# A change to a kernel

A Trainium2 kernel in raw Bass. Each change is traced through the code before it is run; then its result is given, and at the end why.

## The inputs

From the reference program:

~~~python
D_MODEL = 1024
BATCH = 1
SEQ = 256
DEPTH = 4
N_MIXERS = 3
MEM_LEN = 256
BLOCK = 128
ROPE_THETA = 10000.0
NEG = -1e30
LN_EPS = 1e-5
RMS_EPS = 1e-6
A_HEADS = 16
A_KV_HEADS = 4
A_HEAD_DIM = 64
A_WINDOW = 128
LRU_WIDTH = D_MODEL
LRU_BLOCKS = 4
LRU_BLOCK_W = LRU_WIDTH // LRU_BLOCKS
LRU_CONV = 4
LRU_C = 8.0
C_HEADS = 8
C_NOPE = 128
C_ROPE = 64
C_V = 128
C_Q_RANK = 384
C_KV_RANK = 256
X_HEADS = 4
X_HEAD_DIM = D_MODEL // X_HEADS
D_FF = 2816
FFN_CONV = 3
ALPHA = (2.0 * DEPTH) ** 0.25
BETA = (8.0 * DEPTH) ** -0.25
N_A = (DEPTH + 2) // 3
N_B = (DEPTH + 1) // 3
N_C = DEPTH // 3
DEPTH_2 = 2
HEAD_DIM = 64
N_HEADS_TOTAL = D_MODEL // HEAD_DIM
N_MEM_HEADS = 4
N_MIX_HEADS = N_HEADS_TOTAL - N_MEM_HEADS
D_MIX = N_MIX_HEADS * HEAD_DIM
D_MEMQ = N_MEM_HEADS * HEAD_DIM
MEM_TOKENS = 256
CONV_WIDTH = 3
Q_BLOCK = 128
DILATED_BRANCHES = ((128, 1), (512, 4), (2048, 16))
N_MIXERS_2 = 2
N_A_LAYERS = (DEPTH_2 + 1) // 2
N_B_LAYERS = DEPTH_2 // 2
NORM_EPS = 1e-6
def setup_inputs(seed=0):
    out = dict(first_inputs(seed))
    for name, value in second_inputs(seed + 1).items():
        if name != "x":
            out[name + "_2"] = value
    return out
def setup_inputs(seed=0):
    import zlib
    import numpy as np
    out = dict(_drawn_inputs(seed))
    spreads = {}
    factors = {'a_sinks': 4.158,
     'b_conv_b': 6.776,
     'b_b_rgate': 8.0,
     'b_b_igate': 8.0,
     'c_q_norm': 8.0,
     'c_kv_norm': 8.0,
     'f_conv_b': 8.0,
     'norm_mem_2': 4.576,
     'conv_b_2': 2.719}
    for name, (base, spread) in spreads.items():
        noise = np.random.default_rng([zlib.crc32(name.encode()), seed]).standard_normal(out[name].shape)
        drawn = base * np.exp(spread * noise) if base else spread * noise
        out[name] = __import__('jax').numpy.asarray(drawn.astype(out[name].dtype))
    for name, factor in factors.items():
        out[name] = (out[name] * factor).astype(out[name].dtype)
    return out
~~~

## The kernel

This version passes the check below. Parts that the changes do not touch are left out, as marked.

~~~python
from contextlib import ExitStack
import concourse.bass as bass
from concourse import mybir
F32 = mybir.dt.float32
F32R = mybir.dt.float32r
ACT = mybir.ActivationFunctionType
ALU = mybir.AluOpType
AX = mybir.AxisListType.X
P = 128
SEQ = 256
TB = SEQ // P
D = 1024
KT = D // P
# ... lines 14 to 33 left out
SIGNALS = (
# ... lines 35 to 60 left out
    "gate_conv", "conv", "prod", "hid",
# ... lines 62 to 260 left out
def narrow_sums(e, c, units=(0, 1, 2, 3)):
# ... lines 262 to 402 left out
class Sync(Engine):
# ... lines 404 to 462 left out
    def gate_weights(self, blk):
        for name in ("b_w_rgate", "b_w_igate"):
            self.unit_in(rows(self.t[name][0, blk]))
# ... lines 466 to 540 left out
class Tensor(Engine):
# ... lines 542 to 578 left out
        units = [self.take(KT, P) for _ in ks]
# ... lines 580 to 616 left out
        units = []
# ... lines 618 to 717 left out
    def recurrent_block(self):
# ... lines 719 to 725 left out
        def conv_tile(i):
# ... lines 727 to 729 left out
            self.free[k] = ("conv", self.tag, i)
        def turned_tile(i):
# ... lines 732 to 737 left out
            self.free[k] = ("conv", self.tag, i)
        def sigmoids(blk):
            self.h = (self.tag, blk)
            for q in range(2):
                k = SIGMOID_BANKS[blk][q]
# ... lines 743 to 747 left out
                self.used(ins, "made", self.tag, "sig", blk, q)
                self.free[k] = ("kept", self.tag, "sig", blk, q)
# ... lines 750 to 755 left out
        for blk in range(KT // 2):
            sigmoids(blk)
            if blk < 3:
                gate_products(blk)
# ... lines 760 to 947 left out
        units = []
# ... lines 949 to 976 left out
    def feed_forward(self, params, silu_half, memory):
        m = self.m
        def up_half(q, half):
# ... lines 980 to 983 left out
            self.free[k] = ("conv", self.tag, q)
        def turned_tile(q):
# ... lines 986 to 994 left out
            self.free[k] = ("conv", self.tag, q)
# ... lines 996 to 1019 left out
        units = [self.take(1, D) for _ in range(2)]
# ... lines 1021 to 1104 left out
    def units(self, n=1):
        for _ in range(n):
            self.unit += 1
            last = min(self.unit - 1 + AHEAD, self.total - 1)
            if self.limit is not None:
                last = min(last, self.limit)
            while self.split_next <= last:
                self.split(self.split_next)
                self.split_next += 1
    def units_of(self, n):
        self.units(KT // (2 if n > 256 else 4 if n > P else KT))
class Scalar(Splitter):
# ... lines 1117 to 1144 left out
            self.wait_ge("made", self.tag, what, j)
            self.keep(self.copies(dst, m.pair(4 + (j // 2 + 1) % 4), j, 2), what, j, scale=scale)
    def project_tokens(self, what, ks, n, dst):
        self.units_of(n)
        self.wait_ge("made", self.tag, what)
        for b, k in enumerate(ks):
            self.keep([(dst(b), self.m.psum[:, k, 0:n])], what, b)
    def split_banks(self, after, dst, tiles):
        for j in range(0, tiles, 2):
            nt = min(2, tiles - j)
            self.wait_ge("turned", self.tag, after, j)
            self.up(self.eng.copy(dst[0][:, j:j + nt, :], self.m.pair(4 + j // 2)[:, 0:nt, :]),
                    "x_hi", self.tag, after, j)
    def split_half(self, key, b, h):
        self.wait_ge("turned", key, b, h)
        self.up(self.eng.copy(self.m.xt[0][:, h * HALF:(h + 1) * HALF, b * P:(b + 1) * P],
                              self.m.quad(turn_bank(key, b, h))), "x_hi", key, b, h)
    def split_turned(self, key):
        for b in range(TB):
            for h in range(2):
                self.split_half(key, b, h)
    norm_to_features = split_turned
    def keep_first(self):
        for b in range(TB):
            self.units(2)
            self.wait_ge("made", self.tag, "first", b)
            self.keep([(self.m.n_tok[:, b, 0:BANK], self.m.psum[:, 6 + b, :])], "first", b)
    def turn_tokens(self, what, dst, tiles, ks, scale=None):
        for j in range(0, tiles, 2):
            nt = min(2, tiles - j)
            self.wait_ge("turned", self.tag, what, j)
            self.keep(self.copies(dst, self.m.pair(ks[j // 2])[:, 0:nt, :], j, nt), what + "_t", j, scale=scale)
    def start(self):
        self.eng = self.nc.scalar
        self.pt_read = [None, None]
    def memory_keys_values(self):
        m = self.m
        self.split_turned(("start", None))
        self.project_features("k", KT, m.mem_kt)
        for c in range(2):
            self.project_tokens(f"v{c}", (4 + 2 * c, 5 + 2 * c), BANK, lambda b: m.mem_v[:, b, c * BANK:(c + 1) * BANK])
    def turn_params(self):
        for i, (_, r, at) in enumerate(self.m.par_turns):
            self.wait_ge("turned", "par", i)
            self.up(self.eng.copy(self.m.par[:, at:at + r], self.m.psum[:, i % 4, 0:r]), "kept", "par", i)
        self.wait_ge("kept", "par", len(self.m.par_turns) - 1)
    def first_features(self):
        self.split_turned(("first", None))
    def sliding_start(self, j):
        m = self.m
        kw = A_KV * HD
        self.units_of(BANK)
        self.units_of(kw)
        self.turn_tokens("q0", m.qt[:, 0:4, :], 4, (0, 1), SLIDING.scale)
        self.wait_ge("vec", self.tag, "zeroed")
        self.turn_tokens("k", lambda i: m.kt[:, i, :], A_KV, (2, 3))
        self.project_tokens("v", (6, 7), kw, lambda b: m.v[:, b, 0:kw])
    def query_half(self, c):
        self.units(2)
    def keep_query_half(self):
        self.turn_tokens("q1", self.m.qt[:, 4:8, :], 4, (0, 1), SLIDING.scale)
    def recurrent_block(self):
        m = self.m
        lru = lambda off, n=1: m.cols("lru", off, n)
        conv_b, b_r, b_i = (LRU_TAPS * KT + q * KT for q in range(3))
        gate, u = m.qt, m.kt
        r = m.v[:].rearrange("p b (j n) -> p (b j) n", n=SEQ)
        ig = m.e[:].rearrange("p a b (c n) -> p (a b c) n", n=SEQ)
        th = m.pt[:].rearrange("p a b (c n) -> p (a b c) n", n=SEQ)
        pos, neg = (m.small[:, q, 0:KT] for q in (6, 7))
        halves = [slice(0, KT // 2), slice(KT // 2, KT)]
        def base(i):
            self.wait_ge("made", self.tag, "u", i)
            self.up(self.eng.activation(u[:, i, :], m.psum[:, CONV_BANKS[i], 0:SEQ], ACT.Identity,
                                        scale=lru((LRU_TAPS - 1) * KT + i), bias=lru(conv_b + i)),
                    "base", self.tag, i)
        def hidden(blk):
            if blk > 0:
                self.wait_ge("made", self.tag, "sig", blk - 1, 1)
            self.wait_ge("conv", self.tag, 2 * blk + 1)
# ... lines 1225 to 1231 stand in the diff
                ins = self.eng.activation(dst[:, jt, :], m.pair(SIGMOID_BANKS[blk][q])[:, a, :], ACT.Sigmoid,
                                          bias=lru(bias + jt))
            self.up(ins, "kept", self.tag, "sig", blk, q)
        def tanhs(q):
            h = halves[q]
            self.wait_ge("kept", self.tag, "sig", 2 * q + 1, 1)
            self.wait_ge("vec", "rates")
            for j in range(h.start, h.stop):
                ins = self.eng.activation(th[:, j, :], r[:, j, :], ACT.Tanh, scale=pos[:, j:j + 1])
            self.up(ins, "act", self.tag, "tanh", q)
        def decays(q):
            h = halves[q]
            self.wait_ge("act", self.tag, "tanh", q)
            for j in range(h.start, h.stop):
                ins = self.eng.activation(r[:, j, :], r[:, j, :], ACT.Exp, scale=neg[:, j:j + 1])
            self.up(ins, "act", self.tag, "decays", q)
            self.wait_ge("act", self.tag, "decays", q)
            self.wait_ge("pool", self.tag, "gated_in", q)
            self.up(self.eng.activation(u[:, h, :], r[:, h, :], ACT.Square), "exps", self.tag, q)
        def gated(j):
            self.wait_ge("made", self.tag, "gate", j)
            self.up(self.eng.activation(gate[:, 2 * j:2 * j + 2, :], m.pair(j), ACT.Gelu_apprx_tanh),
                    "kept", self.tag, "gate", j)
        def high(j):
            self.wait_ge("prod", self.tag, "gated", j)
            self.wait_ge("made", self.tag, "gate", KT // 2 - 1)
            self.up(self.eng.copy(m.xt[0][:, 2 * j:2 * j + 2, :], u[:, 2 * j:2 * j + 2, :]),
                    "x_hi", self.tag, "out", 2 * j)
        self.keep_first()
        self.units()
        for i in (4, 0, 1):
            base(i)
        self.units()
        base(2)
        base(3)
        hidden(0)
        self.units()
        base(5)
        self.units()
        base(6)
# ... lines 1272 to 1298 stand in the diff
    def rms(self, what, src, width, col):
        squares = self.m.e[:].rearrange("p a b n -> p (a b n)")
        for b in range(TB):
            ins = self.eng.activation(squares[:, b * D:b * D + width], src(b), ACT.Square, scale=width ** -0.5,
                                      accum_out=self.m.norm[:, col + b:col + b + 1])
        self.up(ins, "squared", self.tag, what)
    def latent_start(self):
        m = self.m
        c_kv = C_KVR + C_ROPE
        lat = lambda c0, n: (lambda b: m.tok[:, b, c0:c0 + n])
        self.project_tokens("ckv", (6, 7), c_kv, lat(C_QR, c_kv))
        self.wait_ge("kept", self.tag, "ckv", 1)
        self.rms("ckv", lat(C_QR, C_KVR), C_KVR, 12)
        self.units(3)
        self.split_banks("ckv", m.hid, 2)
        self.wait_ge("vec", self.tag, "zeroed")
        self.wait_ge("turned", self.tag, "kr", 0)
        self.keep(self.copies(lambda i: m.krt[:, i, :], m.psum[:, 5:6, 0:SEQ], 0, 1), "kr_t", 0)
        self.units(1)
        self.wait_ge("made", self.tag, "cq")
        for b in range(TB):
            self.keep([(m.tok[:, b, 0:C_QR], m.psum[:, 2 + b, 0:C_QR])], "cq", b)
        self.wait_ge("kept", self.tag, "cq", 1)
        self.wait_ge("squared", self.tag, "ckv")
        self.rms("cq", lat(0, C_QR), C_QR, 8)
        for g in range(2):
            self.latent_keys(g)
            self.keep_latent_keys(g)
        self.split_banks("cq", m.xt, 3)
        self.units(2)
        for g in range(2):
            self.latent_query(g)
            self.keep_latent_query(g)
        self.turn_tokens("qr", m.qrt, C_HEADS // 2, (0, 1), LATENT.scale)
    def latent_keys(self, g):
        self.units()
    latent_query = latent_keys
    def keep_latent_keys(self, g):
        m = self.m
        ks = (2, 3) if g == 1 else (0, 1)
        self.wait_ge("made", self.tag, "k", g)
        self.keep([(m.kt[:, 2 * g:2 * g + 2, :], m.pair(ks[0]))], "k", g)
        self.wait_ge("made", self.tag, "v", g)
        self.keep([(m.v[:, :, g * 2 * C_V:(g + 1) * 2 * C_V], m.pair(ks[1]))], "v", g)
    def keep_latent_query(self, g):
        self.wait_ge("made", self.tag, "q", g)
        self.keep([(self.m.qt[:, 2 * g:2 * g + 2, :], self.m.pair(4 + g))], "q", g, scale=LATENT.scale)
    def cross_start(self, l):
        self.keep_first()
    def cross_query(self, j, a):
        self.units()
    def keep_cross_queries(self):
        for j in range(2):
            self.keep_cross_query(j)
    def keep_cross_query(self, j):
        self.wait_ge("made", self.tag, "q", j)
        self.keep([(self.m.qt[:, 2 * j:2 * j + 2, :], self.m.pair((4, 6, 0, 1)[j]))], "q", j)
    def output(self, group):
        self.wait_ge("valued", self.tag, group.g)
        src = self.m.pair(group.value_bank())[:, 0:group.of.tiles, :]
        self.up(self.eng.copy(self.m.xt[0][:, group.ts, :], src), "x_hi", self.tag, "out", group.tile0)
    def exponentials(self, group):
        m, a, s = self.m, group.of, group.g % 2
        keys = KEYS[a.mask]
        nm, sm = (m.stat[:, s, q, 0:a.per * TB] for q in (1, 2))
        self.wait_ge("shift", self.tag, group.g)
        if a.sink:
            es = m.small[:, s, 0:a.per * TB]
            self.eng.activation(es, es, ACT.Exp)
        for i in range(a.per):
            src = m.e[:, s, i, :] if a.mask else m.psum[:, group.score_bank(i), :]
            for b in range(TB):
                ins = self.eng.activation(
                    m.e[:, s, i, keys[b]], src[:, keys[b]], ACT.Exp,
                    bias=nm[:, TB * i + b:TB * i + b + 1], scale=1.0 if a.mask else a.scale,
                    accum_out=sm[:, TB * i + b:TB * i + b + 1])
        self.up(ins, "exps", self.tag, group.g)
    def probabilities(self, group):
        m, s, width = self.m, group.g % 2, WIDTH[group.of.mask]
        for i, h in enumerate(group.heads):
# ... lines 1379 to 1516 left out
class Vector(Splitter):
# ... lines 1518 to 1586 left out
    def rotated_block(self, what, k, n, half, b):
        dst = self.m.tok[:, b, half * BANK:half * BANK + n].rearrange("p (h d) -> p h d", d=HD)
        self.wait_ge("made", self.tag, what)
        self.up(self.rope(self.m.psum[:, k, 0:n], n // HD, b, dst), "rotated", self.tag, what, b)
        self.wait_ge("rotated", self.tag, what, b)
        self.call("rotated", self.made["rotated"], "rotated", self.tag, what)
    def sliding_start(self, j):
        m = self.m
        self.zero_padding(m.kt, self.tag, "zeroed")
        sink = m.qrt[:, 0, 0:A_HEADS * TB].rearrange("p (h b) -> p h b", b=TB)
        self.wait_ge("small_in", self.tag)
        self.step(self.eng.tensor_copy(sink, m.small[:, 4, 0:A_HEADS].unsqueeze(2).broadcast_to(
            [P, A_HEADS, TB])), self.tag, "sink")
        kw = A_KV * HD
        self.units_of(BANK)
        self.rotated_tokens("q0", (6, 7), BANK, 1)
        self.units_of(kw)
        self.wait_ge("made", self.tag, "k")
        for b in range(TB):
            keys = m.tok[:, b, 0:2 * kw].rearrange("p (h c d) -> p h c d", c=2, d=HD)
            self.after(self.step(self.rope(m.psum[:, 4 + b, 0:kw], A_KV, b, keys[:, :, 0, :])))
            self.up(self.eng.tensor_copy(keys[:, :, 1, :], keys[:, :, 0, :]), "rotated", self.tag, "k", b)
        self.call("rotated", self.made["rotated"], "rotated", self.tag, "k")
        self.units_of(kw)
    def query_half(self, c):
        self.units(2)
        if c == 1:
            self.wait_ge("turned", self.tag, "k", 2)
            self.rotated_block("q1", 0, BANK, 0, 0)
    def rotate_query_half(self):
        self.rotated_block("q1", 1, BANK, 0, 1)
    def recurrent_block(self):
        m = self.m
        lru = lambda off, n=1: m.cols("lru", off, n)
        gate, u = m.qt, m.kt
        r = m.v[:].rearrange("p b (j n) -> p (b j) n", n=SEQ)
        ig = m.e[:].rearrange("p a b (c n) -> p (a b c) n", n=SEQ)
        th = m.pt[:].rearrange("p a b (c n) -> p (a b c) n", n=SEQ)
        halves = [slice(0, KT // 2), slice(KT // 2, KT)]
        def conv(i):
            out = m.psum[:, CONV_BANKS[i], 0:SEQ]
            self.wait_ge("base", self.tag, i)
            for d in range(1, LRU_TAPS):
                ins = self.eng.scalar_tensor_tensor(
                    u[:, i, d:SEQ], out[:, 0:SEQ - d], lru((LRU_TAPS - 1 - d) * KT + i), u[:, i, d:SEQ],
                    ALU.mult, ALU.add)
                if d < LRU_TAPS - 1:
                    self.after(self.step(ins))
            self.up(ins, "conv", self.tag, i)
        def hidden(blk):
            self.low(m.hid[1][:], u[:, 2 * blk:2 * blk + 2, :], m.hid[0][:], self.tag, blk, 0, 1)
            self.call("ready", self.made["ready"], "ready", (self.tag, blk), "hid")
        def states(q):
            h = halves[q]
            self.wait_ge("act", self.tag, "root", q)
            self.after(self.step(self.eng.tensor_tensor(th[:, h, :], th[:, h, :], ig[:, h, :], ALU.mult)))
            for j in range(h.start, h.stop):
                n = self.step(self.eng.tensor_tensor_scan(u[:, j, :], r[:, j, :], th[:, j, :], 0.0,
                                                          ALU.mult, ALU.add))
            self.after(n)
        def decays(q):
            h = halves[q]
            self.wait_ge("exps", self.tag, q)
            self.up(self.eng.scalar_tensor_tensor(th[:, h, :], u[:, h, :], 1.0, th[:, h, :], ALU.add, ALU.mult),
                    "prod", self.tag, "one_minus", q)
        def gated(j):
            pair = slice(2 * j, 2 * j + 2)
            self.wait_ge("kept", self.tag, "gate", j)
            self.up(self.eng.tensor_tensor(u[:, pair, :], u[:, pair, :], gate[:, pair, :], ALU.mult),
                    "prod", self.tag, "gated", j)
        def lowered(j):
            pair = slice(2 * j, 2 * j + 2)
            self.wait_ge("prod", self.tag, "gated", j)
            self.low(m.xt[1][:, pair, :], u[:, pair, :], m.xt[0][:, pair, :], self.tag, "out", 2 * j, 2)
        self.units(KT // 2)
        conv(0)
        conv(1)
        self.units()
        hidden(0)
        conv(2)
# ... lines 1667 to 1692 stand in the diff
        lowered(2)
        lowered(3)
    def rates_start(self):
        ab = self.m.small[:, 0, 0:KT]
        lm = self.m.cols("lru", LRU_TAPS * KT + 3 * KT, KT)
        self.step(self.eng.scalar_tensor_tensor(ab, lm, -1.0, lm, ALU.mult, ALU.max), "rates", "abs")
    def rates(self):
        ab, sp, w8, pos, neg = (self.m.small[:, q, 0:KT] for q in (0, 1, 5, 6, 7))
        lm = self.m.cols("lru", LRU_TAPS * KT + 3 * KT, KT)
        self.wait_ge("act", "rates", "exp")
        self.after(self.log1p(ab, sp, w8))
        self.after(self.step(self.eng.tensor_scalar(pos, lm, -1.0, 0.0, ALU.mult, ALU.max)))
        self.after(self.step(self.eng.tensor_tensor(sp, sp, pos, ALU.add)))
        self.step(self.eng.tensor_scalar(pos, sp, LRU_C, None, ALU.mult))
        self.step(self.eng.tensor_scalar(neg, sp, -LRU_C, None, ALU.mult), "rates")
    def log1p(self, e, s, w):
        self.after(self.step(self.eng.tensor_scalar(w, e, 2.0, None, ALU.add)))
        self.after(self.step(self.eng.reciprocal(w, w)))
        self.after(self.step(self.eng.tensor_tensor(s, e, w, ALU.mult)))
        self.after(self.step(self.eng.tensor_tensor(w, s, s, ALU.mult)))
        self.after(self.step(self.eng.tensor_scalar(e, w, 1.0 / 15, None, ALU.mult)))
        for c in (13, 11, 9, 7, 5, 3):
            self.after(self.step(self.eng.scalar_tensor_tensor(e, e, 1.0 / c, w, ALU.add, ALU.mult)))
        self.after(self.step(self.eng.scalar_tensor_tensor(s, e, 1.0, s, ALU.add, ALU.mult)))
        return self.step(self.eng.tensor_scalar(s, s, 2.0, None, ALU.mult))
    def rms(self, what, src, dst, col, gain):
        for b in range(TB):
            self.wait_ge("rstd", self.tag, what)
            n = self.up(self.eng.scalar_tensor_tensor(dst(b), src(b), self.m.norm[:, col + 2 + b:col + 3 + b], gain,
                                                      ALU.mult, ALU.mult), "normed", self.tag, what, b, 0)
            self.call("normed", n, "normed", self.tag, what, b, 1)
    def latent_start(self):
        m = self.m
        lat = lambda c0, n: (lambda b: m.tok[:, b, c0:c0 + n])
        dst = lambda c0, n: (lambda b: m.n_tok[:, b, c0:c0 + n])
        self.zero_padding(m.krt, self.tag, "zeroed")
        self.units_of(C_KVR + C_ROPE)
        gain = m.third_row
        self.wait_ge("rows_in", self.tag, "latent")
        self.rms("ckv", lat(C_QR, C_KVR), dst(C_QR, C_KVR), 12, gain[:, C_QR:C_QR + C_KVR])
        kr = m.tok[:, :, 768:896].rearrange("p b (c d) -> p b c d", c=2)
        for b in range(TB):
            self.after(self.step(self.rope(m.tok[:, b, C_QR + C_KVR:C_QR + C_KVR + C_ROPE], 1, b, kr[:, b, 0:1, :])))
            self.up(self.eng.tensor_copy(kr[:, b, 1, :], kr[:, b, 0, :]), "rotated", self.tag, "kr")
        self.units(3)
        self.split_banks("ckv", m.hid, 2)
        self.units(1)
        self.rms("cq", lat(0, C_QR), dst(0, C_QR), 8, gain[:, 0:C_QR])
        self.units(2)
        self.split_banks("cq", m.xt, 3)
        for g in range(2):
            self.units()
            self.wait_ge("made", self.tag, "qr", g)
            for b in range(TB):
                dst = m.tok[:, b, g * SEQ:(g + 1) * SEQ].rearrange("p (h d) -> p h d", h=4)
                self.up(self.rope(m.pair(6 + g)[:, b, :], 4, b, dst), "rotated", self.tag, "qr", g)
                self.wait_ge("rotated", self.tag, "qr", g)
        self.call("rotated", self.made["rotated"], "rotated", self.tag, "qr")
        self.units(2)
    def latent_keys(self, g):
        self.units()
    latent_query = latent_keys
    def cross_start(self, l):
        self.units(KT // 2)
    def cross_query(self, j, a):
        self.units()
    def output(self, group):
        hi, lo = self.m.xt
        self.low(lo[:, group.ts, :], self.m.pair(group.value_bank())[:, 0:group.of.tiles, :], hi[:, group.ts, :],
                 self.tag, "out", group.tile0, group.of.tiles)
    def shift(self, group):
        m, a, s = self.m, group.of, group.g % 2
        keys = KEYS[a.mask]
        n = a.per * TB
        mx, nm = (m.stat[:, s, q, 0:n] for q in (0, 1))
        sink = m.qrt[:, 0, group.g * n:(group.g + 1) * n]
        csum = m.norm[:, 8:8 + 2 * MIX_HEADS]
        if a.mask:
            self.wait_ge("mask_in", self.tag)
        if self.e_read[s] is not None:
# ... lines 1773 to 1908 left out
    def feed_forward(self, params, silu_half, memory):
        m = self.m
        col = lambda o: m.par[:, m.col[params] + o:m.col[params] + o + 1]
        def tile(q):
# ... lines 1913 to 1916 left out
            for d in range(1, TAPS):
                for half in (silu_half, 1 - silu_half):
# ... lines 1919 to 1926 left out
                    else:
                        self.up(ins, "gate_conv" if half == silu_half else "conv", self.tag, q)
            self.wait_ge("silu", self.tag, q)
            self.wait_ge("conv", self.tag, q)
# ... lines 1931 to 2012 left out
class Pool(Engine):
# ... lines 2014 to 2020 left out
        self.before, self.mask_read = ("x_in",), None
# ... lines 2022 to 2072 left out
    def recurrent_block(self):
        m = self.m
        ig = m.e[:].rearrange("p a b (c n) -> p (a b c) n", n=SEQ)
        for q in range(2):
            h = slice(q * KT // 2, (q + 1) * KT // 2)
            self.wait_ge("kept", self.tag, "sig", 2 * q + 1, 1)
            self.wait_ge("conv", self.tag, 4 * q + 3)
# ... lines 2080 to 2183 left out
~~~

## The check

Each version is built for the chip and then run in the instruction-level simulator with its race detector on. The run must end, and the outputs must be finite and agree with the reference within bounds. A version can fail by a data race, a semaphore race, a deadlock, NaN or inf, wrong values, a read of memory that it has not written, or a refusal by the build. The simulator fills memory that was never written with NaN and refuses most reads of bytes that still belong to an earlier tile.

## Change 1, to the kernel above

~~~diff
--- before.py
+++ after.py
@@ -1225,7 +1225,6 @@
             self.up(self.eng.copy(m.hid[0][:], u[:, 2 * blk:2 * blk + 2, :]), "x_hi", self.tag, blk, 0)
         def sigmoids(blk, q):
             dst, bias = ((r, b_r), (ig, b_i))[q]
-            self.units()
             self.wait_ge("made", self.tag, "sig", blk, q)
             for a in range(2):
                 jt = 2 * blk + a
@@ -1272,27 +1271,28 @@
         base(7)
         for blk in range(KT // 2):
             sigmoids(blk, 0)
-            self.units()
             if blk < KT // 2 - 1:
                 hidden(blk + 1)
             sigmoids(blk, 1)
+            if blk < KT // 2 - 1:
+                self.units(3)
             if blk == 2:
                 tanhs(0)
-        self.units()
         tanhs(1)
+        self.units(3)
         decays(0)
         self.units()
         decays(1)
-        self.units()
+        self.units(2)
         for q in range(2):
             self.wait_ge("prod", self.tag, "one_minus", q)
             self.up(self.eng.activation(th[:, halves[q], :], th[:, halves[q], :], ACT.Sqrt), "act", self.tag, "root", q)
         gated(0)
         gated(1)
+        high(0)
+        high(1)
         self.units()
         gated(2)
-        high(0)
-        high(1)
         gated(3)
         high(2)
         high(3)
@@ -1667,26 +1667,26 @@
         conv(3)
         self.units(2)
         conv(4)
-        self.units()
+        conv(5)
         hidden(1)
-        conv(5)
-        self.units(2)
+        self.units(3)
         conv(6)
         hidden(2)
         self.units(3)
         conv(7)
         hidden(3)
-        self.units(8)
+        self.units(3)
+        self.units(3)
         decays(0)
         self.units()
         decays(1)
-        self.units()
+        self.units(2)
         states(0)
         gated(0)
         gated(1)
-        self.units()
         lowered(0)
         lowered(1)
+        self.units()
         states(1)
         gated(2)
         gated(3)
~~~

### Trace

1. The diff, hunk by hunk.
 - Scalar `sigmoids`: one `self.units()` removed per call (8 calls).
 - Scalar tail: the loop's `units()` is replaced by `units(3)` when `blk < 3`. `units()` before `tanhs(1)` becomes `units(3)` after it, and `units()` after `decays(1)` becomes `units(2)`. `high(0)`, `high(1)` move ahead of the last `units()` and `gated(2)`. Touched: weight splits, `kept`, `x_hi`, `xt[0]`.
 - Vector: `units()` between `conv(4)` and `hidden(1)` goes and `conv(5)` precedes `hidden(1)`. `units(2)` becomes 3, 8 becomes 3+3, and 1 after `decays(1)` becomes 2. The last `units()` moves behind `lowered(0)`, `lowered(1)`. Touched: splits, `conv`, `hid[1]`, `xt[1]`.

2. Scalar unit count. Before the loop: `keep_first` 2+2, then four single calls, giving 8. Old loop: 3 per trip, 12, giving 20; then 1+1+1+1 = 24. New: 8, after blk 0 11, blk 1 14, blk 2 17, blk 3 adds none; then 3 → 20, 1 → 21, 2 → 23, 1 → 24. The totals agree.

3. Vector unit count. Old: 4+1+2 = 7, 8, 10, 13, 21, 22, 23, 24. New: 7, 10, 13, 16, 19, 20, 22, 23. Vector now leaves the block one call short of Scalar. Does a split get lost? `units` splits every index from `split_next` to `last = min(self.unit - 1 + AHEAD, self.total - 1)`. `split_next` is sequential, so no index is skipped or taken twice. A short count makes each later split come one call later. At the kernel's end the clamp to `total - 1` covers the last index whenever `AHEAD` is at least 1. The split's identity depends on the index, not on the call site. The open matter is lookahead.

4. Which unit each wait needs. A unit of `take(KT, P)` holds 1024 columns on 128 partitions. The 1024 by 1024 input weight takes 8 (0 to 7), each `gate_weights` block 2, the gate weight 8. The sum is 24, matching step 2. If Tensor takes two units for each `sigmoids(blk)` and then two for gate work, block by block, sig0 is 8,9; gate0 10,11; sig1 12,13; gate1 14,15; sig2 16,17; gate2 18,19; sig3 20,21; gate3 22,23. The Tensor bodies are left out, so this map is inferred from sizes and the printed loop.

5. What does the passing version say of `AHEAD`? Old Vector reaches `hidden(3)` at unit 13 and needs Scalar's `x_hi` for blk 3. Scalar's `hidden(3)` waits `"made", self.tag, "sig", 2, 1`, which under this map needs unit 17 split by both engines. Vector has split to 12+AHEAD, so under this map 12+AHEAD ≥ 17 would be needed and `AHEAD` would be at least 5.

6. Does new Scalar starve Tensor, under this map and at `AHEAD` 5? Trip 0: at 8, split to 7+5 = 12, needs 8 and 9. Trip 1: at 11, to 15, needs 12 and 13. Trip 2: at 14, to 18, needs 16 and 17. Trip 3: at 17, to 21, needs 20 and 21. The last is exact at `AHEAD` 5, and holds. `tanhs(1)` follows, then `units(3)` reaches 24, past gate3's 23.

7. Does new Vector starve it, under the same map and at `AHEAD` 5? `hidden(1)` at 7 splits to 11 and needs 9. `hidden(2)` at 10 splits to 14 and needs 13. `hidden(3)` at 13 splits to 17 and needs 17, as before. `decays(0)` at 19 waits `exps`, behind sig(3,1), unit 21; split to 23. All are covered.

8. Could larger jumps wait on ring slots Tensor frees too late? Scalar's `units(2)` before the roots splits to 22+AHEAD, one more than the old 21+AHEAD at that place. Freeing such a slot needs Tensor to read an earlier unit, gate or sigmoid work; gate products use `xt` and weights and do not need the roots. The ring size is left out, yet the units Tensor must read are among those already supplied.

9. `conv(5)` ahead of `hidden(1)`. `conv(5)` waits `base` 5, which Scalar issues before `sigmoids(0, 0)`, and u tile 5 needs a unit below 8. So it does not depend on `hidden(1)`. Its own `wait_ge("base", self.tag, i)` orders the PSUM read and `u[:, 5, :]`. `hid[0]` and `hid[1]` keep the wait on sig `blk - 1`. No conflict appears.

10. `high(0)` and `high(1)` moved up. They wait `prod gated 0/1` and `made gate 3`. The first comes from Vector after `states(0)`, fed by root 0, which Scalar issued earlier. The second needs unit 23: at `AHEAD` 5 Scalar at 23 has split to 27, Vector at 22 to 26. Does gate 3 need a bank that only `gated(2)` frees? `gated(2)` reads `m.pair(2)` and gate 3 sits in `m.pair(3)`, so its bank is another one. Old `high(0)` also preceded `gated(3)`, so gate 3 was complete without that read. `xt[0]` is overwritten only after the last gate product, by the `made` wait. The reordering closes.

11. `lowered(0)` before `states(1)` on Vector waits `prod gated 0` and, in `low`, the high copy. Scalar's `high(0)` stands after `gated(1)` and needs nothing from `states(1)`. `states(1)` needs root 1, issued before. There is no cycle. The separate slices of `u`, pairs 0 to 1 against `u[:, 4:8, :]`, do not overlap.

12. The one-short Vector after the block. The printed `latent_start` issues its `units` before the waits that use them: it calls `units_of`, `units(3)`, `units(1)` ahead of the matching work. One less out of at least 5 leaves room there. `feed_forward` and any setting of `self.limit` are left out, as is any count check; the printed lines show no failure.

13. Weighing: no new access lacks an ordering wait. The riskiest new access is `high(0)`'s write to `xt[0]`, closed by `self.wait_ge("made", self.tag, "gate", KT // 2 - 1)`. The residual risk is a deadlock through the exact lookahead in step 6 or the Vector drift of one in unseen stages. The forecast is a pass.

Verdict before the run: it passes the check (chance of passing: 69 in 100).

### Result

The version deadlocked.

~~~text
DeadlockException: Deadlock detected!
simulate(): machine quiescent with 27 timeline(s) still parked — deadlock:
  core 0 I-16584: parked on SemWait { wait: SyncWait { sync_type: semaphore, id: 101, ant_name: Some("turned"), wait_mode: sem_ge_imm, wait_value: Some(43), wait_reg: None }, receive_overhead_ns: 8 }
  core 0 I-20460: parked on SemWait { wait: SyncWait { sync_type: semaphore, id: 109, ant_name: Some("x_hi"), wait_mode: sem_ge_imm, wait_value: Some(44), wait_reg: None }, receive_overhead_ns: 7 }
  core 0 I-24271: parked on SemWait { wait: SyncWait { sync_type: semaphore, id: 123, ant_name: Some("var"), wait_mode: sem_ge_imm, wait_value: Some(9), wait_reg: None }, receive_overhead_ns: 35 }
[cut]
~~~

## Trying a fix

Steps 3 and 13 name it: Vector leaves one `units` call short. Likely Scalar waits for `turned` 43, Vector for `x_hi` 44, Pool for `var` 9, all past this block; Tensor's wait is cut. The last Vector `units()` must supply the missing call.

~~~diff
--- before.py
+++ after.py
@@ -1687,5 +1687,5 @@
         lowered(0)
         lowered(1)
-        self.units()
+        self.units(2)
         states(1)
         gated(2)
~~~

Vector now counts 7, 10, 13, 16, 19, 20, 22, 24, so later stages start from the passing version's count. It had also reached 24 before `states(1)`, so no split is asked for ahead of work that stood before it there. Everything before the patched line keeps the order that the run appears to have got through. The remaining risk is a second fault behind the deadlock, such as a race around the moved `high` copies. Chance of passing: 88 in 100.

The patched version passed the check.

The run confirms that the missing call was the fault: with Vector back at 24 the check passes. The patch cures it and keeps every move of the change. The assignment of the three waits to engines, and their place past this block, were guesses at left-out lines and stay unconfirmed. Making one `units(3)` after `hidden(3)` a `units(4)` would also restore 24, untested. The patched version was not run on a chip.

## Why change 1 failed

In `units`, the reach is `min(self.unit - 1 + AHEAD, self.total - 1)`, so the code ties each engine's supply to its call count. Both splitters must supply a unit before any wait that depends on it. Before the change both had made 24 calls by the end of the block. The change left Vector at 23, so from there on its reach was one unit shorter, subject to the clamps. Which wait lacked its unit is not shown, because Tensor's wait is cut and the later stages are partly left out. A chip would hang in such a cycle too: the Trainium skill's page Debugging Trainium Hangs lists unsatisfiable semaphore waits as a cause.

The trace in hindsight. Step 12 went wrong, and the forecast of a pass in step 13 rests on it. Step 3 had found Vector one call short, yet step 12 closed it with "One less out of at least 5 leaves room there". The 5 was a would-be lower bound on `AHEAD` from an inferred map that nothing printed confirms, not spare room. Step 5 had derived that bound by setting the reach equal to the need at one place, so under that map the margin there is zero at `AHEAD` 5. Placing `units` before a wait does not show that its reach includes the unit needed. The printed counts and the reach formula showed a lasting lag before the run, while Scalar's regrouping kept its total.

Step 3 holds: it spoke of the clamp only at the kernel's end and left the lookahead open.

Step 8 also miscounted. Scalar before the roots was at 23 in the old version (20+1+1+1) and is at 23 in the new (17+3+1+2), so both reach `22+AHEAD`, subject to the clamps. Steps 6 and 7 tested sufficiency with `AHEAD` set to its inferred minimum; they located no stall.

To carry over. When prefetch calls are moved or regrouped, count them per engine, up to each wait and in total, against the old version and the partner engine. Treat a lasting shortfall as a likely deadlock unless every later wait is shown to have slack; a lower bound on the lookahead is not slack.
